# A change to a kernel

A Trainium2 kernel in Tile. Each change is traced through the code before it is run; then its result is given, and at the end why.

## The inputs

From the reference program:

~~~python
D_MODEL = 1024
BATCH = 1
SEQ = 1024
DEPTH = 1
GRID_W = 64
CTX_LEN = 256
D_MIX = D_MODEL
GLA_WIDTH = D_MIX // 2
POOL_WIDTH = D_MIX - GLA_WIDTH
GLA_HEADS = 4
GLA_DV = GLA_WIDTH // GLA_HEADS
GLA_DK = GLA_DV // 2
GLA_QK = GLA_HEADS * GLA_DK
GATE_RANK = 16
GATE_NORMALIZER = 16.0
GLA_CHUNK = 64
POOL_GROUPS = 4
POOL_GC = POOL_WIDTH // POOL_GROUPS
POOL_WINDOWS = (2, 4, 8, 16)
N_EXPERTS = 32
TOP_K = 4
D_FF = D_MODEL
SWIGLU_LIMIT = 7.0
SWIGLU_ALPHA = 1.702
EXPERT_BLOCK = 128
N_MOD = 6
EPS = 1e-6
D_IN = 2 * GLA_QK + 2 * GLA_WIDTH + 2 * GATE_RANK + POOL_WIDTH
SPLIT_POINTS = (GLA_QK, 2 * GLA_QK, 2 * GLA_QK + GLA_WIDTH, 2 * GLA_QK + 2 * GLA_WIDTH,
                2 * GLA_QK + 2 * GLA_WIDTH + GATE_RANK, 2 * GLA_QK + 2 * GLA_WIDTH + 2 * GATE_RANK)
kernel_name = "hybrid_gla_pool_moe_diffusion_layer"
_drawn_inputs = setup_inputs
def setup_inputs(seed: int = 0) -> dict:
    key = jax.random.key(seed)
    ks = jax.random.split(key, 32)
    nrm = lambda k, shp, s: jax.random.normal(k, shp, jnp.float32) * s
    L, D, E = DEPTH, D_MODEL, N_EXPERTS
    return {
        "x": nrm(ks[0], (BATCH, SEQ, D), 1.0),
        "c": nrm(ks[1], (BATCH, D), 1.0),
        "ctx": nrm(ks[2], (BATCH, CTX_LEN, D), 1.0),
        "c_ctx": nrm(ks[3], (D,), 1.0),
        "w_ada": nrm(ks[4], (L, D, N_MOD * D), 0.5 * D ** -0.5),
        "b_ada": nrm(ks[5], (L, N_MOD * D), 0.02),
        "norm_mix_w": 1.0 + nrm(ks[6], (L, D), 0.02),
        "norm_mlp_w": 1.0 + nrm(ks[7], (L, D), 0.02),
        "w_in": nrm(ks[8], (L, D, D_IN), D ** -0.5),
        "w_gk_f": nrm(ks[9], (L, GATE_RANK, GLA_QK), GATE_RANK ** -0.5),
        "b_gk_f": jax.random.uniform(ks[10], (L, GLA_QK), jnp.float32, -2.0, 4.0),
        "w_gk_b": nrm(ks[11], (L, GATE_RANK, GLA_QK), GATE_RANK ** -0.5),
        "b_gk_b": jax.random.uniform(ks[12], (L, GLA_QK), jnp.float32, -2.0, 4.0),
        "gla_norm_w": 1.0 + nrm(ks[13], (L, GLA_DV), 0.02),
        "w_pool": nrm(ks[14], (L, POOL_GROUPS, POOL_GC, POOL_GC), POOL_GC ** -0.5),
        "pool_scale": 1.0 + nrm(ks[15], (L, POOL_WIDTH), 0.1),
        "w_out": nrm(ks[16], (L, D_MIX, D), D_MIX ** -0.5),
        "w_router": nrm(ks[17], (L, D, E), D ** -0.5),
        "b_router": nrm(ks[18], (L, E), 0.01),
        "w_gu": nrm(ks[19], (L, E, D, 2 * D_FF), D ** -0.5),
        "b_gu": nrm(ks[20], (L, E, 2 * D_FF), 0.02),
        "w_down": nrm(ks[21], (L, E, D_FF, D), D_FF ** -0.5),
        "b_down": nrm(ks[22], (L, E, D), 0.02),
        "final_norm_w": 1.0 + nrm(ks[23], (D,), 0.02),
    }
def setup_inputs(seed=0):
    import zlib
    import numpy as np
    out = dict(_drawn_inputs(seed))
    spreads = {}
    factors = {'norm_mix_w': 4.972,
     'norm_mlp_w': 11.794,
     'gla_norm_w': 8.0,
     'b_router': 24.069,
     'b_gu': 23.692,
     'b_down': 64.0,
     'final_norm_w': 8.638,
     'pool_scale': 2.725}
    for name, (base, spread) in spreads.items():
        noise = np.random.default_rng([zlib.crc32(name.encode()), seed]).standard_normal(out[name].shape)
        drawn = base * np.exp(spread * noise) if base else spread * noise
        out[name] = __import__('jax').numpy.asarray(drawn.astype(out[name].dtype))
    for name, factor in factors.items():
        out[name] = (out[name] * factor).astype(out[name].dtype)
    return out
~~~

## The kernel

This version passes the check below. Parts that the changes do not touch are left out, as marked.

~~~python
from contextlib import ExitStack
import numpy as np
import concourse.bass as bass
import concourse.tile as tile
from concourse import mybir
from concourse._compat import with_exitstack
F32 = mybir.dt.float32
F32R = mybir.dt.float32r
BF16 = mybir.dt.bfloat16
I32 = mybir.dt.int32
U32 = mybir.dt.uint32
AF = mybir.ActivationFunctionType
ALU = mybir.AluOpType
PSUM = bass.MemoryType.PSUM
ET = mybir.EngineType
P = 128
D = 1024
KT = D // P
NTOK = 1024
NCTX = 256
NT = NTOK // P
GW = 64
NE = 32
# ... lines 24 to 26 left out
CAPR = 32
# ... lines 28 to 44 left out
def tile_hybrid_layer(ctx: ExitStack, tc: tile.TileContext, x, c, ctx_in, c_ctx, w_ada, b_ada, norm_mix_w,
# ... lines 46 to 54 left out
    V, S, G = nc.vector, nc.scalar, nc.gpsimd
# ... lines 56 to 60 left out
        def matmul(self, *a, **k):
            i = nc.tensor.matmul(*a, **k)
            if self.strict:
                tc.keep_in_program_order(i)
# ... lines 65 to 68 left out
    T = InOrder()
    def ld(dst, src):
        tc.keep_in_program_order(nc.sync.dma_start(dst, src))
    def pool(name, **kw):
        return tc.tile_pool(name=name, bufs=kw.pop("bufs", 1), reuse_waits="tile", **kw)
# ... lines 74 to 83 left out
    MS = [mix[:, 2048 * i:2048 * i + 2048] for i in range(4)]
# ... lines 85 to 88 left out
    G.iota(ti, pattern=[[1, P]], base=0, channel_multiplier=-1)
# ... lines 90 to 92 left out
    V.tensor_scalar(ident, tms, 0.0, None, op0=ALU.is_equal)
    ones = cp.tile([P, P], F32, name="ones")
# ... lines 95 to 110 left out
        T.matmul(o, lh, rh, start=start, stop=False)
        T.matmul(o, lh, rl, start=False, stop=False)
        T.matmul(o, ll, rh, start=False, stop=stop)
# ... lines 114 to 144 left out
    tp = inp.enter_context(pool("tp", bufs=2))
# ... lines 146 to 156 left out
        per = 1024 // n
# ... lines 158 to 277 left out
    def later(n, fn):
        todo.append((tick[0] + n, fn))
# ... lines 280 to 305 left out
    V.tensor_tensor(cs_, cs_, cc, op=ALU.mult)
# ... lines 307 to 323 left out
        V.tensor_scalar(xt, xt, rs, None, op0=ALU.mult)
# ... lines 325 to 337 left out
    def ada0(q):
        pg = bank("w")
# ... lines 340 to 348 left out
        rows = tp.tile([P, 512], F32, name="rows", tag="full")
# ... lines 350 to 361 left out
        V.tensor_tensor(sc, sc, bc(0), op=ALU.mult)
        V.tensor_tensor(sh, m[:, :, 0:2], bc(8), op=ALU.add)
        V.tensor_tensor(sh, m[:, :, 64:66], sh, op=ALU.add)
    def ada_chunk(n):
# ... lines 366 to 374 left out
        if k == KT - 1:
            pg = bank("w")
            for j in range(4):
                T.matmul(pg[32 * j:32 * j + 32], ones[:, 0:32], a[:, 512 * j:512 * j + 512], start=True, stop=True)
            rows = tp.tile([P, 512], F32, name="rows", tag="full")
# ... lines 380 to 391 left out
    at = [kp.tile([P, 2, 2, P], F32, name=f"at{d}") for d in range(2)]
# ... lines 393 to 438 left out
        S.activation(gl, gl, AF.Exp, scale=-1.0)
        S.activation(gl, gl, AF.Ln, bias=1.0)
# ... lines 441 to 483 left out
    def s_state(j):
# ... lines 485 to 502 left out
        def f_sp(b):
            if lat:
                sps[b] = wk.tile([P, 2, P], F32, name="sp", tag=f"sp{b}", bufs=1)
                for p in range(2):
                    S.activation(sps[b][:, p], Sd[:, p], AF.Copy, scale=es[:, p, b:b + 1])
# ... lines 508 to 518 left out
    def s_out(j):
# ... lines 520 to 525 left out
        for p in range(2):
            for hh in range(2):
                T.matmul(pO[hh][:, p * P:(p + 1) * P], at[d][:, hh, p],
                         vv[:, t, (2 * p + hh) * P:(2 * p + hh + 1) * P],
                         start=(p == 0), stop=False, skip_group_check=True)
        for p in range(2):
            for hh, b in ((0, 0), (1, 1), (0, 1), (1, 0)):
                hs, bs = slice(64 * hh, 64 * hh + 64), slice(64 * b, 64 * b + 64)
                T.matmul(pO[hh][bs, p * P:(p + 1) * P], qt[hs, p, bs], sps[b][hs, p],
                         start=False, stop=(p == 1), skip_group_check=True)
        ov = o_tile(t).rearrange("p (a h v) -> p h a v", a=2, h=2)
        for hh in range(2):
            src = pO[hh][:, :256].rearrange("p (a v) -> p a v", a=2)
            if t not in seen:
                S.activation(ov[:, hh], src, AF.Copy)
# ... lines 541 to 547 left out
    def finish0(t):
# ... lines 549 to 554 left out
        G.tensor_tensor(rs, sq, nhalf[:, :4], op=ALU.pow)
        FN[t] = rs
    def finish1(t):
        rs = FN.pop(t)
        for h in range(4):
            hs = slice(h * P, (h + 1) * P)
# ... lines 561 to 588 left out
    def pool_points(pb):
        ca = pb.tile([P, RH, 80], F32, name="ca")
        ra = pb.tile([P, 31, GW], F32, name="ra")
        for gi in (3, 2, 1, 0):
# ... lines 593 to 596 left out
            G.memset(ra[:, 0:lo_], 0.0)
            if w > 2:
                G.memset(ra[:, lo_ + RH:wrr], 0.0)
                G.memset(ca[:, :, 0:lo_ - 1], 0.0)
            if w > 4:
                G.memset(ca[:, :, lo_ + GW:n], 0.0)
            dst = ca if w > 2 else ra[:, lo_:lo_ + RH]
            G.tensor_tensor(dst[:, :, lo_:lo_ + GW - 1], src[:, :, 0:GW - 1], src[:, :, 1:GW], op=ALU.add)
            G.tensor_copy(dst[:, :, lo_ - 1:lo_], src[:, :, 0:1])
            if w > 2:
                G.tensor_copy(dst[:, :, lo_ + GW - 1:lo_ + GW], src[:, :, GW - 1:GW])
            yield
            s = 2
            while s < w:
                n -= s
                dst = ra[:, lo_:lo_ + RH] if 2 * s == w else ca[:, :, :n]
                G.tensor_tensor(dst, ca[:, :, :n], ca[:, :, s:s + n], op=ALU.add)
# ... lines 614 to 626 left out
            V.tensor_tensor(poolT[:, gi], res, poolT[:, gi], op=ALU.subtract)
# ... lines 628 to 630 left out
    S.activation(wrh, wr, AF.Copy)
    V.tensor_tensor(wrl, wr, wrh.bitcast(F32), op=ALU.subtract)
    def hidden(rows, which):
        kdone = [0]
        def upto(n):
            while kdone[0] < min(KT, n):
                hidden_k(rows, which, kdone[0])
                kdone[0] += 1
        return upto
    def ev_q(tok):
        def ev(j, p):
            if j < 2:
                S.activation(qT[:, j, tok], p, AF.Copy, scale=0.125)
            else:
                V.tensor_copy(kT[:, j - 2, tok], p)
        return ev
    def ev_v(t0):
        return lambda j, p: S.activation(vr[:, t0 + j], p, AF.Copy)
    def ev_g(t0):
        def ev(j, p):
            sgm = tp.tile([P, 512], F32, name="sgm", tag="full")
# ... lines 652 to 655 left out
        return ev
    def ev_p(tok):
        return lambda j, p: V.tensor_copy(poolT[:, j, tok], p)
    tokA, tokB = slice(0, 512), slice(512, 1024)
# ... lines 660 to 667 left out
    for k in range(KT):
# ... lines 669 to 672 left out
        _, wh, wl = next_unit()
        fl = (k == 0, k == KT - 1)
        for j in range(2):
            cs = slice(j * P, (j + 1) * P)
            mm3(pk_[j][:, :NCTX], wh[:, 0, cs], wl[:, 0, cs], hi[:, k, :NCTX], lo[:, k, :NCTX], *fl)
        for j in range(2):
            cs = slice(j * P, (j + 1) * P)
            mm3(pv_[j], hi[:, k, cs], lo[:, k, cs], wh[:, 0, 256:], wl[:, 0, 256:], *fl)
    for j in range(2):
        V.tensor_copy(kcT[:, j], pk_[j][:, :NCTX])
        S.activation(vcr[:, j], pv_[j], AF.Copy)
    proj_r(NCTX, [(0, slice(0, 128), slice(512, 640)), (64, slice(128, 256), slice(512, 640))])
# ... lines 685 to 690 left out
    def mix_to(half, n):
        while mdone.setdefault(half, 0) < min(n, KT):
            s = mdone[half]
            pm = bank("t")
            if s < 4:
# ... lines 696 to 698 left out
                S.activation(hi[:, s], pm, AF.Copy)
                V.tensor_tensor(lo[:, s], pm, hi[:, s].bitcast(F32), op=ALU.subtract)
            else:
# ... lines 702 to 704 left out
                S.activation(hi[:, s], pm, AF.Copy, scale=wnc)
                V.scalar_tensor_tensor(lo[:, s], pm, wnc, hi[:, s].bitcast(F32), op0=ALU.mult, op1=ALU.subtract)
# ... lines 707 to 710 left out
    pb = inp.enter_context(pool("pb"))
    ppt = pool_points(pb)
    credit = [0.0]
    def weave(gen, m=0, ada=True):
        n = R1.pop(0) if R1 else 0
        for _ in gen:
# ... lines 717 to 720 left out
            for _ in range(m):
# ... lines 722 to 725 left out
    T.strict = True
# ... lines 727 to 729 left out
    proj_r(512, [(0, tokA, slice(0, 512))])
    weave(block("R", 512, 512, ev_v(0)))
    for i in range(4):
        ld(rowsB[i], xr[(4 + i) * P:(5 + i) * P, :])
# ... lines 734 to 737 left out
    proj_r(512, [(64, slice(0, 512), slice(0, 512))])
    written.add("qk")
    wpl = gp.tile([P, 4, P], F32, name="wpl", tag="wrp")
    ld(wpl, w_pool[0].rearrange("g c d -> c g d"))
    psb = tp.tile([P, 512], F32, name="psb", tag="full")
    ld(psb, pool_scale[0:1, :].broadcast_to([P, 512]))
    G.tensor_tensor(wpl, wpl, psb.rearrange("p (g d) -> p g d", g=4), op=ALU.mult)
    weave(block("R", 512, 512, ev_v(4)))
    written.add("v")
    for dst in (acc, h2d):
        for r0, n in ((NTOK, P), (NTOK + P, PAD - P)):
            ld(dst[r0:r0 + n].rearrange("r (a b) -> r a b", b=P), ones[:n, None, :].to_broadcast([n, D // P, P]))
# ... lines 750 to 754 left out
    for i, r in enumerate(rowsA):
        ld(r, xr[i * P:(i + 1) * P, :])
# ... lines 757 to 760 left out
    def pre_g(kd):
        hidA(kd + 4)
        if kd >= 4:
            for _ in ppt:
# ... lines 765 to 770 left out
    written.add("g")
    for _ in ppt:
        pass
    inp.close()
    rp = ctx.enter_context(pool("rp", side="right"))
# ... lines 776 to 782 stand in the diff
    itmp = tabT.rearrange("p h t -> p (h t)")[:, :CAP].bitcast(I32)
    G.iota(itmp, pattern=[[1, CAP]], base=0, channel_multiplier=0)
    V.tensor_copy(io, itmp)
    pcols = rp.tile([P, 2], F32, name="pcol")
    pcol = pcols[:, 0:1]
    tcol = rp.tile([P, 2, NT], F32, name="tcol")
    for i, w in enumerate((P, 4 * P)):
        for j, t in enumerate(SEQ):
            G.memset(tcol[:, i, j:j + 1], float(w * t))
    pci = rp.tile([P, 1], I32, name="pci")
    G.iota(pci, pattern=[[0, 1]], base=0, channel_multiplier=1)
    V.tensor_copy(pcol, pci)
    V.tensor_scalar(pcols[:, 1:2], pcol, 4.0, None, op0=ALU.mult)
    jcol = rp.tile([P, 1], F32, name="jcol")
    for j in range(4):
        V.memset(jcol[32 * j:32 * j + 32], float(j))
    emod = rp.tile([P, 1], F32, name="emod")
    V.scalar_tensor_tensor(emod, jcol, -32.0, pcol, op0=ALU.mult, op1=ALU.add)
    rsel = rp.tile([P, 2, 8], F32, name="rsel")
    rhot = rp.tile([P, 8], BF16, name="rhot")
    V.scalar_tensor_tensor(rsel[:, 0], io[:, 0:8], -4.0, emod.to_broadcast([P, 8]), op0=ALU.mult, op1=ALU.add)
    V.tensor_scalar(rsel[:, 1], rsel[:, 0], 0.0, None, op0=ALU.is_ge)
    V.scalar_tensor_tensor(rhot, rsel[:, 0], 4.0, rsel[:, 1], op0=ALU.is_lt, op1=ALU.mult)
    jeq = rp.tile([P, 4], F32, name="jeq")
    V.tensor_scalar(jeq, io[:, 0:4], jcol, None, op0=ALU.is_equal)
    ltm = rp.tile([P, NE], F32, name="ltm")
    V.tensor_scalar(ltm, io[:, 0:NE], emod, None, op0=ALU.is_lt)
    scol = rp.tile([P, 3], F32, name="scol")
    dcol = rp.tile([P, 3], F32, name="dcol")
    V.tensor_scalar(scol[:, 0:1], pcol, 4096.0, None, op0=ALU.add)
    V.tensor_scalar(dcol[:, 0:1], pcol, float(NTOK), None, op0=ALU.add)
    for g in range(2):
        V.tensor_scalar(scol[:, 1 + g:2 + g], emod, 4096.0 + CAP0 + CAPR * g, None, op0=ALU.add)
        V.tensor_scalar(dcol[:, 1 + g:2 + g], emod, float(NTOK + CAP0 + CAPR * g), 4.0, op0=ALU.add, op1=ALU.mult)
    lt = rp.tile([P, P], BF16, name="lt")
    V.tensor_scalar(lt, tms, 0.0, None, op0=ALU.is_gt)
    V.scalar_tensor_tensor(lt, ident, -4096.0, lt, op0=ALU.mult, op1=ALU.add)
    onb = rp.tile([P, P], BF16, name="onb")
    V.memset(onb, 1.0)
    mb = rp.tile([P, NT, NE], BF16, name="mb")
    pre = rp.tile([P, NT + 1, NE], BF16, name="pre")
    V.memset(pre[:, 0], 4096.0 / P)
    linc = rp.tile([NE, NE], F32, name="linc")
    V.tensor_scalar(linc, tms[:NE, :NE], 0.0, None, op0=ALU.is_ge)
    capc = rp.tile([NE, 1], F32, name="capc")
    capt = rp.tile([NE, 1], F32, name="capt")
    V.tensor_scalar(capc, pcol[:NE], float(NREM), float(CAPR), op0=ALU.is_lt, op1=ALU.mult)
    V.tensor_scalar(capt, pcol[:NE], 1.0, float(CAPR), op0=ALU.is_lt, op1=ALU.mult)
    V.tensor_tensor(capc, capc, capt, op=ALU.add)
# ... lines 832 to 848 stand in the diff
    ld(wrt, w_router[0].rearrange("(k p) e -> p k e", p=P))
    brt = bp.tile([P, NE], F32, name="brt")
    ld(brt, b_router[0:1, :].broadcast_to([P, NE]))
    m24 = bp.tile([24, P], F32, name="m24")
    for i, src in enumerate((modd[2:4, :], modd[4:6, :])):
        ld(m24[8 * i:8 * i + 8], src.rearrange("a (k p) -> (a k) p", p=P))
    ld(m24[16:24], norm_mlp_w[0].rearrange("(k p) -> k p", p=P))
    cbr = bp.tile([P, NE], F32, name="cbr")
    def router_consts():
# ... lines 858 to 864 left out
        for k in range(KT):
            T.matmul(pb_[:, :NE], m[:, k:k + 1].to_broadcast([P, P]), wrt[:, k], start=(k == 0), stop=(k == KT - 1))
        V.tensor_tensor(cbr, pb_[:, :NE], brt, op=ALU.add)
        V.tensor_tensor(wrt, wrt, a2[:, :, None].to_broadcast([P, KT, NE]), op=ALU.mult)
# ... lines 869 to 878 left out
    def ev_out(half, cb):
        last = half == 0 and cb == 1
        def then(f, *a):
            if last:
                f(*a)
            else:
                later(1, lambda: f(*a))
        cs = slice(512 * cb, 512 * cb + 512)
        def ev(j, p):
# ... lines 888 to 896 left out
        def part1(t, j):
# ... lines 898 to 902 left out
            S.activation(hT, pp, AF.Copy)
# ... lines 904 to 910 left out
        def part2(t, j):
# ... lines 912 to 917 left out
            else:
# ... lines 919 to 921 left out
                if half == 0:
                    later(0 if j < 3 else 98, lambda: put_h2(t, j > 1))
        return ev
    def route(t):
# ... lines 926 to 933 left out
        V.tensor_tensor(eq, io[:, None, :NE].to_broadcast([P, TOPK, NE]),
                        ixf[:, :, None].to_broadcast([P, TOPK, NE]), op=ALU.is_equal)
        with nc.allow_low_precision(reason="zeros and ones, at most one of them set"):
            V.tensor_reduce(mb[:, i], eq.rearrange("p r e -> p e r"), axis=mybir.AxisListType.X, op=ALU.add)
        V.tensor_tensor(pre[:, i + 1], pre[:, i], mb[:, i], op=ALU.add)
        later(1 if t in OT[1] else 99, lambda: weights(i, m8, eq))
    def weights(i, m8, eq):
        ex = h2b["pool"].tile([P, TOPK], F32, name="ex", tag="ex", bufs=2)
        V.tensor_scalar(ex, m8[:, 0:TOPK], m8[:, 0:1], None, op0=ALU.subtract)
        sm = h2b["pool"].tile([P, 1], F32, name="sm", tag="sm", bufs=2)
        S.activation(ex, ex, AF.Exp, accum_out=sm)
        V.reciprocal(sm, sm)
        V.tensor_scalar(ex, ex, sm, None, op0=ALU.mult)
        V.tensor_tensor(eq, eq, ex[:, :, None].to_broadcast([P, TOPK, NE]), op=ALU.mult)
# ... lines 948 to 956 left out
    def put_h2(t, by_pool=False):
        u = h2b["pool"].tile([P, D], F32, name="h2", tag="h2", bufs=2)
        if by_pool:
            S.activation(u, h_rows(t), AF.Copy, scale=rsq[:, t:t + 1])
        for cs in (slice(0, 512), slice(512, 1024)):
            if by_pool:
                G.tensor_tensor(u[:, cs], u[:, cs], h2b["a2"][:, cs], op=ALU.mult)
                G.tensor_tensor(u[:, cs], u[:, cs], h2b["sh"][:, cs], op=ALU.add)
# ... lines 965 to 984 left out
    later(3, router_consts)
    weave(block("R", 512, 512, ev_out(1, 0), pre_mix(1), 4))
    for _ in gpt:
        pass
    T.strict = False
# ... lines 990 to 996 left out
    ld(nwb, norm_mlp_w[0:1, :].broadcast_to([P, D]))
    for dst, r in ((h2b["sh"], 2), (h2b["a2"], 4)):
        ld(dst, modd[r:r + 2, :].rearrange("a n -> (a n)")[None, :].broadcast_to([P, D]))
    V.scalar_tensor_tensor(h2b["a2"], h2b["a2"], 1.0, nwb, op0=ALU.add, op1=ALU.mult)
# ... lines 1001 to 1007 stand in the diff
    flush(50)
    with tc.high_priority():
        positions(1)
    flush()
# ... lines 1012 to 1015 left out
    rp = ctx.enter_context(pool("rp2", side="right"))
    g2b = rp.tile([P, D], F32, name="g2b")
    nc.scalar.dma_start(g2b, modd[6:8, :].rearrange("a n -> (a n)")[None, :].broadcast_to([P, D]))
    posm = rp.tile([P, NT, NE], F32, name="posm")
# ... lines 1020 to 1026 stand in the diff
    ixl = rp.tile([P, 1], I32, name="ixl")
    ms = ctx.enter_context(ExitStack())
    mps = ms.enter_context(ExitStack())
    pgu = mps.enter_context(pool("pgu", space=PSUM))
    pdn = mps.enter_context(pool("pdn", space=PSUM))
    prm = mps.enter_context(pool("prm", space=PSUM))
    ptr = mps.enter_context(pool("ptr", space=PSUM))
    tp = ms.enter_context(pool("tp3"))
    with tc.high_priority():
# ... lines 1036 to 1040 left out
        crow = tp.tile([P, NE + 1], F32, name="crow")
        V.tensor_copy(crow, pc[:, 0:NE + 1])
        cnt = crow[:, NE:NE + 1]
        rk = tp.tile([P, 2, NE], F32, name="rk")
        V.tensor_scalar(rk[:, 0], crow[:, 0:NE], cnt, None, op0=ALU.is_gt)
        V.scalar_tensor_tensor(rk[:, 1], crow[:, 0:NE], cnt, ltm, op0=ALU.is_equal, op1=ALU.mult)
        rank = tp.tile([P, 1], F32, name="rank")
        V.tensor_reduce(rank, rk.rearrange("p a e -> p (a e)"), axis=mybir.AxisListType.X, op=ALU.add)
        eqr = tp.tile([P, NE], F32, name="eqr")
        V.tensor_scalar(eqr, io[:, 0:NE], rank, None, op0=ALU.is_equal)
        pbd = tp.tile([P, 4, NE], F32, name="pbd")
        V.tensor_tensor(pbd, eqr[:, None, :].to_broadcast([P, 4, NE]),
                        jeq[:, :, None].to_broadcast([P, 4, NE]), op=ALU.mult)
        T.matmul(pe_[:, 0:NE], pcol[:NE].to_broadcast([NE, P]), eqr[:NE], start=True, stop=True)
        T.matmul(pe_[:, NE:2 * NE], cnt[:NE].to_broadcast([NE, P]), eqr[:NE], start=True, stop=True)
        V.tensor_copy(erow, pe_[0:1, 0:NE])
        py = prm.tile([P, 2, P], F32, name="py", tag="r")
        for h in range(2):
            T.matmul(py[:, h], tabT[:, h], pbd.rearrange("p j e -> p (j e)"), start=True, stop=True)
        V.tensor_copy(posm.rearrange("p t e -> p (t e)"), py.rearrange("p h r -> p (h r)"))
        for g in range(3):
            V.tensor_scalar(dfl[:, g], pe_[:, NE:2 * NE], scol[:, g:g + 1], dcol[:, g:g + 1],
# ... lines 1063 to 1070 stand in the diff
    def route_weights():
        flat = lg.rearrange("p t e -> p (t e)")
        S.activation(lgn, lg, AF.Copy)
        G.tensor_tensor(bdg, bdg, g2b[0:96], op=ALU.mult)
        px = ptr.tile([P, 2, P], F32, name="px", tag="t")
        for h in range(2):
            T.transpose(px[:, h], flat[:, h * P:(h + 1) * P], ident)
        wT = tp.tile([P, 2, P], F32, name="wT")
        S.activation(wT, px, AF.Copy)
        py = ptr.tile([P, 2, P], F32, name="pyw", tag="t")
        for h in range(2):
            T.matmul(py[:, h], wT[:, h], pbd.rearrange("p j e -> p (j e)"), start=True, stop=True)
        V.tensor_copy(flat, py.rearrange("p h r -> p (h r)"))
        eq = tp.tile([P, NT, NE], F32, name="eq")
        S.activation(info[:, :, :, 2], lg, AF.Copy)
        V.tensor_tensor(eq, lg, info[:, :, :, 2], op=ALU.subtract)
        S.activation(info[:, :, :, 3], eq, AF.Copy)
        V.tensor_tensor(eq, eq, info[:, :, :, 3], op=ALU.subtract)
        S.activation(info[:, :, :, 4], eq, AF.Copy)
        for j in range(4):
            S.activation(g2r[32 * j:32 * j + 32], g2b[32 * j:32 * j + 32, 256 * j:256 * j + 256], AF.Copy)
    def route_blocks():
        erb = tp.tile([NE, 2 * NE + 1], F32, name="erb")
        V.tensor_copy(erb[:, 0:NE], pe_[:NE, 0:NE])
        nb = tp.tile([NE, 1], F32, name="nb")
        tmp1 = tp.tile([NE, 1], F32, name="tmp1")
        over = tp.tile([NE, 1], F32, name="over")
        pcs = ptr.tile([NE, 8], F32, name="pcs", tag="t")
        T.matmul(pcs[:, 0:1], eqr[:NE], cnt[:NE], start=True, stop=True)
        V.tensor_tensor(over, pcs[:, 0:1], cap4, op=ALU.subtract)
# ... lines 1101 to 1105 left out
        pb = ptr.tile([P, 3, NE], F32, name="pblk", tag="t")
        nbb = tp.tile([NE, 2, MAXBLK], F32, name="nbb")
        V.tensor_copy(nbb[:, 0], nb.to_broadcast([NE, MAXBLK]))
        V.tensor_copy(nbb[:, 1], capc.to_broadcast([NE, MAXBLK]))
        T.matmul(pb[:MAXBLK, 0], nbb[:, 0], linc, start=True, stop=True)
        T.matmul(pb[:MAXBLK, 1], nbb[:, 0], ident[:NE, :NE], start=True, stop=True)
        T.matmul(pb[:MAXBLK, 2], nbb[:, 1], ident[:NE, :NE], start=True, stop=True)
        inc = tp.tile([MAXBLK, 3, NE], F32, name="inc")
        V.tensor_copy(inc, pb[:MAXBLK])
        V.tensor_copy(nblk1[:, 0:1], inc[0:1, 0, NE - 1:NE])
        V.tensor_scalar(nblk1[:, 1:2], inc[0:1, 0, NE - 1:NE], 1.0, None, op0=ALU.min)
        le = tp.tile([MAXBLK, NE], F32, name="le")
        V.tensor_scalar(le, inc[:, 0], pcol[:MAXBLK], None, op0=ALU.is_le)
        rb_ = tp.tile([MAXBLK, 1], F32, name="rb_")
        V.tensor_reduce(rb_, le, axis=mybir.AxisListType.X, op=ALU.add)
        V.tensor_tensor(le, le, inc[:, 1], op=ALU.mult)
        first = tp.tile([MAXBLK, 1], F32, name="first")
        V.tensor_reduce(first, le, axis=mybir.AxisListType.X, op=ALU.add)
        row = tp.tile([MAXBLK, 136], F32, name="row")
        V.memset(row, 0.0)
        V.tensor_scalar(row[:, 0:NE], io[:MAXBLK, 0:NE], rb_, None, op0=ALU.is_equal)
        capb = tp.tile([MAXBLK, 1], F32, name="capb")
        V.tensor_tensor(le, row[:, 0:NE], inc[:, 2], op=ALU.mult)
        V.tensor_reduce(capb, le, axis=mybir.AxisListType.X, op=ALU.add)
        eb = tp.tile([MAXBLK, 1], F32, name="eb")
        V.tensor_tensor(le, row[:, 0:NE], erb[:, 0:NE], op=ALU.mult)
        V.tensor_reduce(eb, le, axis=mybir.AxisListType.X, op=ALU.add)
        for i in range(3):
            V.tensor_scalar(row[:, (i + 1) * NE:(i + 2) * NE], io[:MAXBLK, 0:NE], eb, None, op0=ALU.is_equal)
        V.tensor_tensor(first, pcol[:MAXBLK], first, op=ALU.subtract)
        V.scalar_tensor_tensor(row[:, 4 * NE:4 * NE + 1], first, float(P), capb, op0=ALU.mult, op1=ALU.add)
        ebi = tp.tile([MAXBLK, 1], I32, name="ebi")
# ... lines 1138 to 1143 left out
    xp = ms.enter_context(pool("xp2", bufs=2))
    ap = ms.enter_context(pool("ap"))
    acc4 = acc.rearrange("t (j n) -> (t j) n", j=4)
    h2d4 = h2d.rearrange("t (j n) -> (t j) n", j=4)
# ... lines 1148 to 1163 stand in the diff
        nslot[0] += 1
        return slots[nslot[0] % 8]
    heavy, light = list(range(NREM)), list(range(NREM, NE))
    order = []
    for ch in dbg.get("ORD") or "HHHLLH" + "LH" * 12 + "LL":
        order.append(heavy.pop(0) if ch == "H" else light.pop() if len(order) < 2 else light.pop(0))
    assert sorted(order) == list(range(NE))
    nrem = [2 if r == 0 else 1 if r < NREM else 0 for r in order]
    R = {}
    def prep_sel(i, parts=None):
        r = order[i]
        sel = xp.tile([P, NT, CAP], BF16, name="sel", tag="sel")
        for cs in parts or [slice(0, CAP0 + CAPR * nrem[i])]:
            w = cs.stop - cs.start
            s_ = V.tensor_tensor(sel[:, :, cs], io[:, None, cs].to_broadcast([P, NT, w]),
                                 posm[:, :, r:r + 1].to_broadcast([P, NT, w]), op=ALU.is_equal)
            if parts:
                tc.keep_in_program_order(s_)
        R["sel", i] = sel
    def route_main(i, pq, main):
        r, sel = order[i], R["sel", i]
        for t in range(NT):
            T.matmul(pq[:, 0, main], sel[:, t, 0:P], info[:, t, r, main], start=(t == 0), stop=(t == NT - 1))
    def route_rem(i, pq, rem):
        r, sel = order[i], R["sel", i]
        for g in range(nrem[i]):
            for t in range(NT):
                for j in range(4):
                    T.matmul(pq[32 * j:32 * j + 32, 1 + g, rem], sel[:, t, P + CAPR * g:P + CAPR * (g + 1)],
                             info[:, t, r, rem], start=(t == 0), stop=(t == NT - 1))
    def gather_main(i, pq):
        r = order[i]
        ix = xp.tile([P, 1], I32, name="ix", tag="ix", bufs=4)
        s_ = V.scalar_tensor_tensor(ix, pq[:, 0, 0:1], pq[:, 0, 1:2], dfl[:, 0, r:r + 1], op0=ALU.add, op1=ALU.add)
        if i == 0:
            tc.keep_in_program_order(s_)
        xg = xp.tile([P, D], F32, name="xg2", tag="xg2", bufs=1)
        nc.gpsimd.indirect_dma_start(out=xg, out_offset=None, in_=h2d,
                                     in_offset=bass.IndirectOffsetOnAxis(ap=ix[:, 0:1], axis=0))
        R["ix", i], R["xg", i] = ix, xg
    def gather_rem(i, pq):
        r = order[i]
        R["ixr", i], R["xq", i] = [], []
        for g in range(nrem[i]):
# ... lines 1208 to 1211 left out
            nc.gpsimd.indirect_dma_start(out=xr_, out_offset=None, in_=h2d4,
                                         in_offset=bass.IndirectOffsetOnAxis(ap=ir[:, 0:1], axis=0))
# ... lines 1214 to 1220 left out
    def prep_route(i):
        pq = ptr.tile([P, 3, 8], F32, name="pq", tag="t")
        route_main(i, pq, slice(0, 5))
        route_rem(i, pq, slice(2, 7))
# ... lines 1225 to 1227 left out
    def transpose_split(src, q, dst):
        pp = ptr.tile([P, 4, P], F32, name="pps", tag="t")
# ... lines 1230 to 1232 left out
        part = slice(4 * q, 4 * q + 4)
        S.activation(dst[:, 0, part], pp, AF.Copy)
        V.tensor_tensor(dst[:, 1, part], pp, dst[:, 0, part].bitcast(F32), op=ALU.subtract)
    def transpose_rem(src, dst):
        pp = ptr.tile([P, 2, P], F32, name="ppr", tag="t")
        for i in range(2):
            T.transpose(pp[:, i], src[:, i * P:(i + 1) * P], ident)
        S.activation(dst, pp, AF.Copy)
# ... lines 1241 to 1269 left out
    RAW, HL, EV = {}, {}, {}
    AHEAD_LOAD, AHEAD_SPLIT = 5, 2
    pos_load, pos_split = [0], [0]
    def load_to(n):
        while pos_load[0] < min(n, len(stream)):
            kind, e, k = stream[pos_load[0]]
            s = wslot()
            if e not in EV:
                EV[e] = nc.values_load(erow[0:1, order[e]:order[e] + 1], engines=[ET.SP], min_val=0, max_val=NE - 1)
            ev = bass.ds(EV[e], 1)
            if kind == "gu":
                nc.sync.dma_start(s, w_gu[ev, k * P:(k + 1) * P, :].rearrange("e p n -> (e p) n"))
            else:
                nc.sync.dma_start(s.rearrange("p (k n) -> p k n", n=D),
                                  w_down[ev, k * P:(k + 2) * P, :].rearrange("e (k p) n -> p (e k) n", p=P))
            RAW[kind, e, k] = s
            pos_load[0] += 1
    def split_to(n):
        while pos_split[0] < min(n, len(stream)):
            key = stream[pos_split[0]]
            hl = hlp.tile([P, 2, 2048], F32R, name="hl", tag="hl")
            if pos_split[0] == 0:
                for u in range(2):
                    cs = slice(1024 * u, 1024 * u + 1024)
                    split(hl[:, :, cs], RAW[key][:, cs])
            else:
                split(hl, RAW[key])
# ... lines 1297 to 1304 stand in the diff
        if nrem[e]:
            rs.append(prm.tile([P, 512], F32, name="pR", tag="r"))
        if nrem[e] > 1:
            rs.append(pdn.tile([P, 2, 512], F32, name="pR1", tag="d")[:, 0])
        GU[e] = (g, rs)
    def gu_bias(e):
        g, rs = GU[e]
        q, j = divmod(order[e], 8)
        for n in range(4):
            rows = slice(32 * n, 32 * n + 32)
            T.matmul(g[:, n], rhot[rows, j:j + 1].to_broadcast([32, P]), bq[rows, q], start=False, stop=False)
    def gu_chunk(e, k):
# ... lines 1317 to 1320 left out
            mm3(g[:, n], xT[:, 0, k], xT[:, 1, k], hl[:, 0, n * 512:n * 512 + 512],
                hl[:, 1, n * 512:n * 512 + 512], k == 0, k == KT - 1)
        if k == (3 if rs else 1):
            gu_bias(e)
# ... lines 1325 to 1336 stand in the diff
                             raw[:, :, 256 * j:256 * j + 256], start=False, stop=(q == KT - 1))
    def act_unit(gate, up, w, tag, bufs):
        g = ap.tile([P, w], F32, name="ag", tag="ag" + tag)
        t = ap.tile([P, w], F32, name="at", tag="at" + tag, bufs=bufs)
        V.tensor_scalar(g, gate, 7.0, None, op0=ALU.min)
        S.activation(g, g, AF.Gelu_apprx_sigmoid)
        V.tensor_scalar(t, up, 1.0, -6.0, op0=ALU.add, op1=ALU.max)
        V.scalar_tensor_tensor(t, t, 8.0, g, op0=ALU.min, op1=ALU.mult)
# ... lines 1345 to 1358 left out
    def dn_chunk(e, k0):
# ... lines 1360 to 1370 left out
        for g, (r, aq) in enumerate(zip(rs, R["aqT", e])):
            for k in range(KT):
                for j in range(4):
                    T.matmul(r[32 * j:32 * j + 32], aq[:, k % 2, 32 * (k // 2):32 * (k // 2) + 32],
                             raws[k // 2][:, k % 2, 256 * j:256 * j + 256],
                             start=(g == 0 and k == 0), stop=(k == KT - 1), skip_group_check=True)
    def finish_e(e):
# ... lines 1378 to 1380 left out
        if e == NE - 1:
            for n in range(2):
                cs = slice(512 * n, 512 * n + 512)
# ... lines 1384 to 1391 left out
        nc.gpsimd.indirect_dma_start(out=acc, out_offset=bass.IndirectOffsetOnAxis(ap=ix[:, 0:1], axis=0),
                                     in_=y, in_offset=None, compute_op=ALU.add)
        for g, r in enumerate(rs):
            yq = ap.tile([P, 256], F32, name="yq", tag="yq", bufs=2)
            V.scalar_tensor_tensor(yq, r, wc[:, 1 + g:2 + g], g2r, op0=ALU.mult, op1=ALU.mult)
            nc.gpsimd.indirect_dma_start(out=acc4, out_offset=bass.IndirectOffsetOnAxis(ap=ixr[g][:, 0:1], axis=0),
                                         in_=yq, in_offset=None, compute_op=ALU.add)
    F = {}
# ... lines 1400 to 1405 left out
    def final_tables():
        F["y"] = ap.tile([P, 2, D], F32R, name="yhl", tag="aT")
        F["to"] = xp.tile([P, D], F32R, name="to", tag="xg2", bufs=1)
        row = ap.tile([P, D], F32, name="trow", tag="agm")
        G.iota(row.bitcast(I32), pattern=[[1, D]], base=0, channel_multiplier=0)
# ... lines 1411 to 1414 left out
        F["fw"] = ap.tile([P, D], F32, name="fw", tag="bq")
        nc.sync.dma_start(F["fw"], final_norm_w[None, :].broadcast_to([P, D]))
        st = F["st"] = xp.tile([P, 2, D], F32R, name="wb", tag="xT")
        S.activation(st[0:96, 1], bdg, AF.Copy)
        G.tensor_tensor(st[32:64, 1], bdg[32:64], st[32:64, 1].bitcast(F32), op=ALU.subtract)
        w3 = ap.tile([P, NT, 3, NE], F32, name="w3", tag="y")
        S.activation(w3, lgn[:, :, None, :].to_broadcast([P, NT, 3, NE]), AF.Copy)
        F["w3"] = w3
    def final_weights(h):
        pw = ptr.tile([P, 4, P], F32, name="pw3", tag="t")
# ... lines 1425 to 1427 left out
        S.activation(dst[0:96], pw[0:96], AF.Copy)
        V.tensor_tensor(dst[64:96], pw[64:96], dst[64:96].bitcast(F32), op=ALU.subtract)
    def final_out():
# ... lines 1431 to 1434 left out
        rs = [xp.tile([P, 1], F32, name="fr", tag="fr", bufs=NT) for _ in range(NT)]
        F["pb"] = {}
        def biases(t):
            i = SEQ.index(t)
            pb = pfp.tile([P, 2, 512], F32, name="pF", tag="f", bufs=4)
            for n in range(2):
                T.matmul(pb[:, n], F["st"][0:96, 0, i * P:(i + 1) * P], F["st"][0:96, 1, 512 * n:512 * n + 512],
                         start=True, stop=False)
            F["pb"][t] = pb
        def share(t):
            pb, h = F["pb"][t], F["h"][t]
            for n in range(2):
                for u in range(2):
                    T.matmul(pb[:, n], to[:, t * P:(t + 1) * P], yh[:, u, 512 * n:512 * n + 512],
                             start=False, stop=(u == 1))
            tc.keep_in_program_order(V.tensor_tensor(h, pb.rearrange("p a n -> p (a n)"), h, op=ALU.add))
# ... lines 1451 to 1453 left out
            G.tensor_scalar(ss, ss, EPS, None, op0=ALU.add)
            G.tensor_tensor(rs[t], ss, nhalf[:, 0:1], op=ALU.pow)
        def scaled(t):
            h = F["h"][t]
            if t in FP:
                S.activation(h, h, AF.Copy, scale=rs[t])
                G.tensor_tensor(h, h, fw, op=ALU.mult)
# ... lines 1461 to 1463 left out
        T.strict = True
# ... lines 1465 to 1481 left out
    with tc.high_priority():
        for i in range(2):
            if i == 0:
                prep_sel(0, (slice(0, P), slice(P, P + CAPR * nrem[0])))
            pq = ptr.tile([P, 3, 8], F32, name="pq", tag="t")
            route_main(i, pq, slice(0, 2))
            gather_main(i, pq)
            if i == 0:
                prep_sel(1, (slice(0, CAP0 + CAPR * nrem[1]),))
            pq = pdn.tile([P, 3, 8], F32, name="pqr", tag="d")
            route_rem(i, pq, slice(5, 7))
            gather_rem(i, pq)
            if i == 0:
                load_to(1)
                tc.keep_in_program_order(G.memset(slots[(nslot[0] + 1) % 8][0:1, 0:1], 0.0))
# ... lines 1497 to 1506 left out
    for i in range(2):
        pq = ptr.tile([P, 3, 8], F32, name="pq", tag="t")
        route_main(i, pq, slice(2, 5))
        route_rem(i, pq, slice(2, 5))
        slot_weights(i, pq)
    T.strict = True
# ... lines 1513 to 1547 left out
    T.strict = False
    ms.close()
    with ExitStack() as st:
# ... lines 1551 to 1554 left out
        ptr = st.enter_context(tc.tile_pool(name="ptr2", bufs=1, space=PSUM, reuse_waits="tile"))
        again = nc.values_load(nblk1[0:1, 1:2], min_val=0, max_val=1)
        with tc.For_i(0, again, 1):
            nc.gpsimd.indirect_dma_start(out=acc, out_offset=bass.IndirectOffsetOnAxis(ap=ixl[:, 0:1], axis=0),
                                         in_=slots[0][:, 0:D], in_offset=None, compute_op=ALU.add)
            eall = op.tile([1, MAXBLK], I32, name="eall")
            nc.sync.dma_start(eall, ove.rearrange("b o -> o b"))
            nblk = nc.values_load(nblk1[0:1, 0:1], min_val=0, max_val=MAXBLK - 1)
            with tc.For_i(0, nblk, 1) as ib:
# ... lines 1564 to 1569 stand in the diff
                    nc.sync.dma_start(s, w_gu[bass.ds(ev, 1), k * P:(k + 1) * P, :].rearrange("e p n -> (e p) n"))
                    wg.append(s)
                ohb = orow[:, None, 0:NE].to_broadcast([P, NT, NE])
                tt = op.tile([P, NT, NE], F32, name="tt")
# ... lines 1574 to 1576 left out
                V.tensor_scalar(pe, pe, orow[:, 4 * NE:4 * NE + 1], None, op0=ALU.subtract)
# ... lines 1578 to 1585 left out
                V.tensor_tensor(sel, io[:, None, 0:P].to_broadcast([P, NT, P]),
                                pe[:, :, None].to_broadcast([P, NT, P]), op=ALU.is_equal)
                pq = ptr.tile([P, 8], F32, name="opq", tag="t")
# ... lines 1589 to 1599 left out
                nc.gpsimd.indirect_dma_start(out=xg, out_offset=None, in_=h2d,
                                             in_offset=bass.IndirectOffsetOnAxis(ap=ix[:, 0:1], axis=0))
                def transp(src, name):
                    dst = op.tile([P, KT, P], F32, name=name)
                    for qq in range(2):
                        pp = ptr.tile([P, 4, P], F32, name="opp", tag="t")
                        for i in range(4):
                            k = 4 * qq + i
                            T.transpose(pp[:, i], src[:, k * P:(k + 1) * P], ident)
# ... lines 1609 to 1622 stand in the diff
                for k in range(0, KT, 2):
                    s = ow.tile([P, 2, D], F32, name="owd", tag="ow")
                    nc.sync.dma_start(s, w_down[bass.ds(ev, 1), k * P:(k + 2) * P, :]
                                      .rearrange("e (k p) n -> p (e k) n", p=P))
# ... lines 1627 to 1629 left out
                s_ = op.tile([P, D], F32, name="os_")
                V.tensor_scalar(g, pg[:, 0:2].rearrange("p a n -> p (a n)"), 7.0, None, op0=ALU.min)
                S.activation(s_, g, AF.Gelu_apprx_sigmoid)
                V.tensor_scalar(t_, pg[:, 2:4].rearrange("p a n -> p (a n)"), 1.0, -6.0, op0=ALU.add, op1=ALU.max)
                V.scalar_tensor_tensor(t_, t_, 8.0, s_, op0=ALU.min, op1=ALU.mult)
# ... lines 1635 to 1641 left out
                nc.gpsimd.indirect_dma_start(out=acc, out_offset=bass.IndirectOffsetOnAxis(ap=ix[:, 0:1], axis=0),
# ... lines 1643 to 1645 left out
            for t in range(NT):
                rs_ = slice(t * P, (t + 1) * P)
                h = op.tile([P, D], F32, name="oh", tag="oh", bufs=2)
                nc.sync.dma_start(h, acc[rs_, :])
                pw = ptr.tile([P, P], F32, name="opw", tag="t")
                T.transpose(pw[:NE], lgn[:, SEQ.index(t)], ident)
                wt = op.tile([NE, P], F32, name="owt", tag="owt")
                S.activation(wt, pw[:NE], AF.Copy)
# ... lines 1654 to 1664 left out
_INS = ['x', 'c', 'ctx', 'c_ctx', 'w_ada', 'b_ada', 'norm_mix_w', 'norm_mlp_w', 'w_in', 'w_gk_f', 'b_gk_f',
        'w_gk_b', 'b_gk_b', 'gla_norm_w', 'w_pool', 'pool_scale', 'w_out', 'w_router', 'b_router', 'w_gu',
        'b_gu', 'w_down', 'b_down', 'final_norm_w']
# ... lines 1668 to 1686 left out
~~~

## The check

Each version is built for the chip and then run in the instruction-level simulator with its race detector on. The run must end, and the outputs must be finite and agree with the reference within bounds. A version can fail by a data race, a semaphore race, a deadlock, NaN or inf, wrong values, a read of memory that it has not written, or a refusal by the build. The simulator fills memory that was never written with NaN and refuses most reads of bytes that still belong to an earlier tile. Tile gives a tile its slot at its first write; tiles of one tag take their slots in the order in which the code first writes them, while other ready work may be reordered; a deadlock over slots is found when the kernel is built. The race detector takes semaphore waits and drains, with what follows from them, as order. Queue order serves between TensorE's matmuls and transposes, except in the row-tile case below; on another engine it does not order a compute instruction's write after an earlier compute instruction's read, whatever the distance. It also counts as data races, when nothing orders them, two engines on one PSUM bank and 32-partition quadrant, reads included; two matmuls from different row tiles of one tiling mode into one bank and quadrant; and two Pool instructions in which different Q7 cores both read or both write the same 16 partitions, the cores being counted from each operand's start partition. A wait on an engine's compute instruction covers its earlier compute instructions. Most reads of SBUF or PSUM bytes last written under another tensor's name are refused, padding included.

## Change 1, to the kernel above

~~~diff
--- before.py
+++ after.py
@@ -776,7 +776,7 @@
     outp = ExitStack()
     bp = outp.enter_context(pool("bp", side="right"))
     lg = rp.tile([P, NT, NE], F32, name="lg")
-    ball = MS[1][:, 0:D].bitcast(BF16)
+    bt = MS[1][:, 0:768].bitcast(BF16).rearrange("p (i n) -> p i n", i=3)
     bdg = MS[1][0:96, D:2 * D]
     io = rp.tile([P, CAP], F32, name="io")
     tabT = rp.tile([P, 2, P], F32, name="tabT")
@@ -832,17 +832,16 @@
     V.tensor_scalar(capc, capc, float(CAP0), None, op0=ALU.add)
     cap4 = rp.tile([NE, 1], F32, name="cap4")
     V.tensor_scalar(cap4, capc, 4096.0, None, op0=ALU.add)
-    def build_ball():
-        V.memset(ball, 0.0)
-        b1 = MS[0]
+    def build_bt():
+        b1 = MS[0][:, 0:512]
+        for n in range(4):
+            ld(b1[32 * n:32 * n + 32], b_gu[0][:, 512 * n:512 * n + 512])
         for i in range(3):
-            ld(b1[32 * i:32 * i + 32], b_gu[0])
             ld(bdg[32 * i:32 * i + 32], b_down[0])
-        S.activation(ball[0:96], b1[0:96], AF.Copy)
-        for q, n in ((slice(32, 64), 1), (slice(64, 96), 2)):
-            for _ in range(n):
-                G.tensor_tensor(b1[q], b1[q], ball[q], op=ALU.subtract)
-                S.activation(ball[q], b1[q], AF.Copy)
+        for i in range(3):
+            S.activation(bt[:, i], b1, AF.Copy)
+            if i < 2:
+                V.tensor_tensor(b1, b1, bt[:, i], op=ALU.subtract)
     g1b = bp.tile([P, D], F32, name="g1b")
     ld(g1b, modd[0:2, :].rearrange("a n -> (a n)")[None, :].broadcast_to([P, D]))
     wrt = bp.tile([P, KT, NE], F32, name="wrt")
@@ -1001,7 +1000,7 @@
     weave(block("R", 512, 512, ev_out(1, 1), pre_next, 4))
     for i, t in enumerate(OT[1]):
         later(2 + 3 * i, lambda t=t: put_h2(t))
-    later(3, build_ball)
+    later(3, build_bt)
     weave(block("R", 512, 512, ev_out(0, 0), pre_mix(0), 4))
     positions(0)
     weave(last_block(ev_out(0, 1)))
@@ -1020,7 +1019,6 @@
     lgn = rp.tile([P, NT, NE], F32, name="lgn")
     info = rp.tile([P, NT, NE, 7], BF16, name="info")
     g2r = rp.tile([P, 256], F32, name="g2r")
-    ohp = rp.tile([P, NE], BF16, name="ohp")
     dfl = rp.tile([P, 3, NE], F32, name="dfl")
     nblk1 = rp.tile([1, 2], I32, name="nblk1")
     erow = rp.tile([1, NE], I32, name="erow")
@@ -1063,8 +1061,6 @@
                             op0=ALU.is_le, op1=ALU.mult)
             if g:
                 V.tensor_scalar(dfl[:, g], dfl[:, g], jcol, None, op0=ALU.add)
-    V.tensor_copy(ohp, eqr)
-    V.memset(ohp[96:128], 0.0)
     for i, v in enumerate((0, 5)):
         S.activation(info[:, :, :, v], tcol[:, i, :, None].to_broadcast([P, NT, NE]), AF.Copy)
         S.activation(info[:, :, :, v + 1], pcols[:, i:i + 1, None].to_broadcast([P, NT, NE]), AF.Copy)
@@ -1148,16 +1144,15 @@
     nslot = [0]
     bq = ap.tile([P, 4, 512], BF16, name="bq", tag="bq")
     def bias_rows():
-        perm = tp.tile([P, NE, 4], BF16, name="perm")
+        perm = ap.tile([P, 2 * D], BF16, name="perm", tag="y")[:, 0:1536].rearrange(
+            "p (a q n j i) -> p a q n j i", a=3, q=4, n=4, j=8)
         V.memset(perm, 0.0)
         for i in range(3):
-            V.tensor_copy(perm[32 * i:32 * i + 32, :, i], eqr[32 * i:32 * i + 32])
-        flat = perm.rearrange("p r i -> p (r i)")
+            V.tensor_copy(perm[:, i, :, :, :, i], pbd.rearrange("p n (q j) -> p q n j", q=4))
         for q in range(4):
             pb = ptr.tile([P, 512], F32, name="pbq", tag="t")
-            for n in range(4):
-                T.matmul(pb[32 * n:32 * n + 32], flat[0:96, 32 * q:32 * q + 32], ball[0:96, n * 512:n * 512 + 512],
-                         start=True, stop=True)
+            for i in range(3):
+                T.matmul(pb, perm[:, i, q].rearrange("p n j i -> p (n j i)"), bt[:, i], start=(i == 0), stop=(i == 2))
             S.activation(bq[:, q], pb, AF.Copy)
     slots = RS + [MS[0], MS[2], MS[3]] + RX
     def wslot():
@@ -1297,8 +1292,6 @@
             HL[key] = hl
             pos_split[0] += 1
     GU, DN = {}, {}
-    def onehot(i, n):
-        return ohp[:, order[i]:order[i] + 1].to_broadcast([P, n])
     def gu_start(e):
         g = pgu.tile([P, 4, 512], F32, name="pG", tag="g")
         rs = []
@@ -1325,12 +1318,16 @@
         if k % 4 < 3:
             return
         raws = [(q, RAW.pop(("gu", e, q)).rearrange("p (h n) -> p h n", h=2)) for q in range(k - 3, k + 1)]
-        bf = ball[:, 0:2048].rearrange("p (h n) -> p h n", h=2)
         for r, xq in zip(rs, R["xqT", e]):
             if k == 3:
-                for j in range(4):
-                    T.matmul(r[32 * j:32 * j + 32], onehot(e, CAPR), bf[:, :, 256 * j:256 * j + 256],
-                             start=True, stop=False)
+                s_, jj = divmod(order[e], 8)
+                for h in range(2):
+                    for j in range(4):
+                        rows = slice(64 * h + 32 * (j // 2), 64 * h + 32 * (j // 2) + 32)
+                        T.matmul(r[32 * j:32 * j + 32, 256 * h:256 * h + 256],
+                                 rhot[rows, jj:jj + 1].to_broadcast([32, CAPR]),
+                                 bq[rows, s_, 256 * (j % 2):256 * (j % 2) + 256],
+                                 start=(h == 0), stop=False, skip_group_check=True)
             for q, raw in raws:
                 for j in range(4):
                     T.matmul(r[32 * j:32 * j + 32], xq[:, q % 2, 32 * (q // 2):32 * (q // 2) + 32],
@@ -1564,6 +1561,8 @@
                 ev = nc.values_load(eall[0:1, bass.ds(ib, 1)], engines=[ET.SP], min_val=0, max_val=NE - 1)
                 orow = op.tile([P, 136], F32, name="orow")
                 nc.sync.dma_start(orow, ovt[bass.ds(ib, 1), :].broadcast_to([P, 136]))
+                brow = op.tile([1, 2048], F32, name="brow")
+                nc.sync.dma_start(brow, b_gu[0][bass.ds(ev, 1), :])
                 wg, wd = [], []
                 for k in range(KT):
                     s = ow.tile([P, 2048], F32, name="owg", tag="ow")
@@ -1609,14 +1608,9 @@
                         S.activation(dst[:, 4 * qq:4 * qq + 4], pp, AF.Copy)
                     return dst
                 xT = transp(xg, "oxT")
-                po_ = ptr.tile([P, 8], F32, name="opo", tag="t")
-                T.matmul(po_[:3 * NE, 0:1], orow[0:1, NE:4 * NE], ones[0:1, 0:1], start=True, stop=True)
-                ohl = op.tile([P, P], BF16, name="ohl")
-                V.memset(ohl, 0.0)
-                V.tensor_copy(ohl[0:96], po_[0:96, 0:1].to_broadcast([96, P]))
                 pg = pgu.tile([P, 4, 512], F32, name="opg")
                 for n in range(4):
-                    T.matmul(pg[:, n], ohl, ball[:, n * 512:n * 512 + 512], start=True, stop=False)
+                    T.matmul(pg[:, n], ones[0:1, 0:P], brow[:, n * 512:n * 512 + 512], start=True, stop=False)
                 for k in range(KT):
                     for n in range(4):
                         T.matmul(pg[:, n], xT[:, k], wg[k][:, n * 512:n * 512 + 512], start=False, stop=(k == KT - 1))
~~~

### Trace

1. The hunks in order.
- `ball` (`MS[1][:, 0:D]` as BF16) becomes `bt`, `MS[1][:, 0:768]` as BF16 `[P, 3, 512]`.
- `build_bt` loads `b_gu` into `b1 = MS[0][:, 0:512]`, column block n on partitions 32n, and splits it into three BF16 parts.
- `later(3, build_bt)` replaces `later(3, build_ball)`.
- `ohp` and its two writers are removed.
- `bias_rows`: `perm` moves to pool `ap`, tag "y"; three 128-row matmuls per q accumulate into `pb` (tag "t").
- `onehot` is removed.
- `gu_chunk`, k == 3: eight 32-row matmuls `rhot` × `bq` into `r` (`pR` tag "r", `pR1` tag "d").
- Overflow loop: `brow` `[1, 2048]` F32 is loaded from `b_gu[0][ev]`.
- Overflow loop: `ones[0:1, 0:P]` × `brow` replaces `po_` and `ohl`.

2. Shapes of `bt`. 768 F32 columns are 1536 BF16 = 3 × 512. `bdg` sits at columns 1024 to 2047 of `MS[1]`, so the two are disjoint. `b_gu[0][:, 512n:512n+512]` is `[32, 512]`, matching `b1[32n:32n+32]`. All 128 partitions of `b1` are loaded for n = 0..3.

3. The split. For i = 0, `bt[:,0]` = bf16(b), then `b1 -= bt[:,0]`. For i = 1 the same is done on the remainder. For i = 2 only the copy runs. Both inputs of `V.tensor_tensor(b1, b1, bt[:, i])` start at partition 0. The three parts sum to the bias to near fp32 accuracy. `bt` is fully written, so the removed `V.memset(ball, 0.0)` leaves no hole; `bt` is read only by `bias_rows`.

4. `perm` indices. 3 × 4 × 4 × 8 × 4 = 1536, equal to the slice. `pbd[p, n, r]` is 1 where n = p // 32 and r is the rank of expert p % 32. The copy writes `perm[p, i, q, n, j, i] = pbd[p, n, 8q + j]`, three free dims, and the memset zeroes the rest first. Output row m = 32n + 4j + i' of `pb` receives, summed over i, `bt[32n + e, i']` for e of rank 8q + j, and zero for i' = 3. Example: q = 1, n = 2, j = 3, i' = 1 gives row 77 = part 1 of `b_gu[e, 1024:1536]` for rank 11. The old code put `flat` column 32q + 4j + i on row 32n + 4j + i, the same layout. `rhot[p, j]` is 1 where 4j ≤ p % 32 < 4j + 4, so `gu_bias` sums the same four rows as before. Each value is a single BF16 number, exact in `bq`.

5. `pb` accumulation. One bank, all 128 partitions, `start=(i == 0)`, one row tile: queue order serves, and the ScalarE copy waits through Tile.

6. Tag "y". `perm` is 4096 bytes per partition. `w3` in that tag is 8 × 3 × 32 × 4 = 3072 bytes; `y` is scattered as rows of `acc`, D F32 = 4096 bytes, but its allocation line is left out. `perm` is released after the twelve matmuls, which need `bt`, `pbd` and slot "t", none of which waits on a `y` in the printed lines. The call site of `bias_rows` is left out. `ohp` and the old `perm` (256 bytes) are freed, so growth is small.

7. Values of the remainder bias. The data matmuls write `r[32j:32j+32]` with `raw[:, :, 256j:256j+256]`, so column half h holds weight columns 1024h + 256j. In `bq` that is block n = 2h + j // 2 at offset 256(j % 2), with rows 32n = 64h + 32(j // 2). This equals `rows`. The indices are right.

8. Flags of those eight matmuls.

| h | j | rows | output partitions | columns | start |
|---|---|---|---|---|---|
| 0 | 0 | 0:32 | 0:32 | 0:256 | True |
| 0 | 1 | 0:32 | 32:64 | 0:256 | True |
| 0 | 2 | 32:64 | 64:96 | 0:256 | True |
| 0 | 3 | 32:64 | 96:128 | 0:256 | True |
| 1 | 0 | 64:96 | 0:32 | 256:512 | False |
| 1 | 1 | 64:96 | 32:64 | 256:512 | False |
| 1 | 2 | 96:128 | 64:96 | 256:512 | False |
| 1 | 3 | 96:128 | 96:128 | 256:512 | False |

The Trainium skill, "PSUM — Partial Sum Buffer", states that a first matmul clears the written bits of the whole bank on the quadrants it writes, and that a later matmul overwrites where the bit is clear. In issue order h = 0 clears each quadrant, h = 1 overwrites columns 256:512, and the data matmuls add. Executed one after another the sums would be right.

9. Are the h = 0 and h = 1 matmuls ordered? `r` is `[P, 512]` F32, 2 KiB per partition, one bank; `pR1[:, 0]` is likewise one bank. Both operands and the output have 32 partitions, so each matmul is a 32-row, 32-column tile. The Trainium skill, "TensorE: Matmul & The Clock Gate", states that the row tile comes from the operands' start partition and that matmuls in distinct row groups run concurrently. Quadrant 0 is written from row tile 0 (h = 0, j = 0) and from row tile 64 (h = 1, j = 0), four instructions apart. Quadrant 2 is written from row tiles 32 and 96. Same bank, same quadrant, same tiling mode, different row tiles.

10. Does a line close it? `T.strict` only calls `tc.keep_in_program_order`, which fixes issue order. `skip_group_check=True` names a group check, not a wait. Nothing from another engine lies between the eight matmuls, and `rhot` and `bq` are ready before the first. Tile gives two TensorE instructions queue order only, and the check excludes queue order across row tiles. The PSUM page adds that such writes collide and that software must synchronise them; disjoint columns of the bank do not help. The removed code used `onehot`, all 128 rows from partition 0, so it had a single row tile. `gu_bias` avoids the hazard by sending row tile n to its own bank `g[:, n]`. The block runs for the first expert, `order[0]` = 0 with `nrem` 2, and for every heavy expert, outside any runtime condition. The conflict stands.

11. Overflow loop. `ev` is loaded for `ET.SP`, and the new DMA is on `nc.sync`. `ones[0:1, 0:P]` and `brow` are both F32, one row at partition 0, and each n has its own bank with `start=True`. The following matmuls are 128-row and accumulate. `brow` adds 8 KiB to `op`; the total cannot be formed from the printed lines. `ball` is no longer read here, and `orow[:, NE:4*NE]` merely goes unused.

12. Removed names. The printed lines hold no remaining use of `ohp`, `onehot`, `ball` or `bf`. The removed `V.memset(ohp[96:128])` ordered nothing else.

13. Weighing. Shapes, indices and values are consistent in every hunk. A space refusal from `brow` or a slot cycle on tag "y" is possible only through lines left out. The fault of steps 9 and 10 is certain on every schedule: matmuls from row tiles 0 and 64 write one bank and quadrant of `pR` with queue order alone. The forecast is a data race reported at the first expert's k == 3 chunk.

Verdict before the run: it fails with a data race (chance of passing: 7 in 100).

### Result

The version failed with a data race.

~~~text
PsumBankConflict: PSUM bank conflict (core 0): PE WRITE(pR_5076) and the earlier PE WRITE(pR_5076) both use PSUM bank 6, partitions 0-31, and nothing orders them: the earlier instruction is PE instruction #2774 and engine PE is only synchronized with PE instructions through #2728. PSUM collision: two Tensor Engine matmuls from different row tiles (stationary operands at SBUF partitions 0 and 64, tiling mode 32x32) write the same PSUM bank quadrant (partitions 0-31 and 0-31) without ordering. The PE array runs different row tiles of one tiling mode concurrently; on trn2 this is NRT error 1004 (PSUM_COLLISION) at 4 or more fp32 columns per matmul and silently wrong sums at 1-2 columns.
Prior Instruction I-5148 :  PE Matmult out=[dt.float32@pR_5076_set:[[512, 32], [1, 256]]] in=[dt.bfloat16@bq_4715_set:[[2048, 32], [1, 256]], dt.bfloat16@rhot_3226_set:[[8, 32], [0, 32]]] start_tensor_calc=True stop_tensor_calc=False tile_size=(32, 32) tile_position=(0, 0) ldweights=False 
Current Instruction I-5152 :  PE Matmult out=[dt.float32@pR_5076_set+256:[[512, 32], [1, 256]]] in=[dt.bfloat16@bq_4715_set+131072:[[2048, 32], [1, 256]], dt.bfloat16@rhot_3226_set+512:[[8, 32], [0, 32]]] start_tensor_calc=False stop_tensor_calc=False tile_size=(32, 32) tile_position=(64, 0) ldweights=False 
~~~

## Trying a fix

Steps 9 and 10 found this fault: the message's two writes of `pR_5076` are h = 0, j = 0 (`bq` partition 0) and h = 1, j = 0 (`bq` partition 64, output offset 256), both on bank 6, partitions 0-31, instructions I-5148 and I-5152.

~~~diff
--- before.py
+++ after.py
@@ -1020,4 +1020,5 @@
     info = rp.tile([P, NT, NE, 7], BF16, name="info")
     g2r = rp.tile([P, 256], F32, name="g2r")
+    rhotn = rp.tile([P, 4, 8], BF16, name="rhotn")
     dfl = rp.tile([P, 3, NE], F32, name="dfl")
     nblk1 = rp.tile([1, 2], I32, name="nblk1")
@@ -1062,4 +1063,6 @@
             if g:
                 V.tensor_scalar(dfl[:, g], dfl[:, g], jcol, None, op0=ALU.add)
+    V.tensor_tensor(rhotn, rhot[:, None, :].to_broadcast([P, 4, 8]),
+                    jeq[:, :, None].to_broadcast([P, 4, 8]), op=ALU.mult)
     for i, v in enumerate((0, 5)):
         S.activation(info[:, :, :, v], tcol[:, i, :, None].to_broadcast([P, NT, NE]), AF.Copy)
@@ -1320,17 +1323,16 @@
         raws = [(q, RAW.pop(("gu", e, q)).rearrange("p (h n) -> p h n", h=2)) for q in range(k - 3, k + 1)]
         for r, xq in zip(rs, R["xqT", e]):
+            for q, raw in raws:
+                for j in range(4):
+                    T.matmul(r[32 * j:32 * j + 32], xq[:, q % 2, 32 * (q // 2):32 * (q // 2) + 32],
+                             raw[:, :, 256 * j:256 * j + 256], start=(q == 0), stop=(q == KT - 1))
             if k == 3:
                 s_, jj = divmod(order[e], 8)
                 for h in range(2):
                     for j in range(4):
-                        rows = slice(64 * h + 32 * (j // 2), 64 * h + 32 * (j // 2) + 32)
                         T.matmul(r[32 * j:32 * j + 32, 256 * h:256 * h + 256],
-                                 rhot[rows, jj:jj + 1].to_broadcast([32, CAPR]),
-                                 bq[rows, s_, 256 * (j % 2):256 * (j % 2) + 256],
-                                 start=(h == 0), stop=False, skip_group_check=True)
-            for q, raw in raws:
-                for j in range(4):
-                    T.matmul(r[32 * j:32 * j + 32], xq[:, q % 2, 32 * (q // 2):32 * (q // 2) + 32],
-                             raw[:, :, 256 * j:256 * j + 256], start=False, stop=(q == KT - 1))
+                                 rhotn[:, 2 * h + j // 2, jj:jj + 1].to_broadcast([P, CAPR]),
+                                 bq[:, s_, 256 * (j % 2):256 * (j % 2) + 256],
+                                 start=False, stop=False, skip_group_check=True)
     def act_unit(gate, up, w, tag, bufs):
         g = ap.tile([P, w], F32, name="ag", tag="ag" + tag)
~~~

`rhot` times `jeq` is zero outside row block 2h + j // 2, so 128-row matmuls pick the same rows, all from row tile 0, where queue order serves. The first data matmul now starts the whole 512 columns of its quadrant, and the bias adds to them. The new tile takes 64 bytes per partition, as `ohp` did. What remains is the race-hidden part: the tolerances. Chance of passing: 82 in 100.

The patched version passed the check.

The run confirms that the masked 128-row matmuls, with the `q == 0` data matmuls starting the group, pass every check; the patched version was not run on a chip. The patch cures the fault: one row tile now writes each quadrant of `r`. It gives up the change's 32-row bias operands and adds a 64-byte tile. Neither moving the bias nor masking it was tested alone.

## Why change 1 failed

The rule stands in the message and in the Trainium skill, "PSUM — Partial Sum Buffer", which agree: different row tiles of one tiling mode must not write one bank and quadrant unsynchronised. At 256 columns a chip would be harmed too, with error 1004 (not run on a chip).

The earlier kernel used `onehot`, 128 rows from partition 0, a single row tile.

The trace in hindsight. Steps 9 and 10 decided it. The `rhot` offset 512 = 64 × 8 leaves `jj` = 0 and the `bq` offset 131072 = 64 × 2048 leaves `s_` = 0, which confirms rank 0, the first expert.

Step 3 is false in "`bt` is read only by `bias_rows`": `V.tensor_tensor(b1, b1, bt[:, i])` in `build_bt` also reads parts 0 and 1, after writing them.

Steps 6, 11 and 12 rested on left-out lines. The patched version built and passed with `perm` in tag "y" and with `brow`, so the doubts on space and a slot cycle close. No fault showed in `perm`'s slot or in `brow`'s space.

To carry over. When a change gives matmuls operands that cover only part of the 128 partitions, list each matmul's tiling mode and operand start partition beside its output bank and quadrant. Two different row tiles of one tiling mode on one bank and quadrant need separate banks or quadrants, a wait or an explicit drain between them, or operands moved to one row tile, as with a masked full-height operand, even when the columns are disjoint.
